# A change to a kernel

A Trainium2 kernel in raw Bass. Each change is traced through the code before it is run; then its result is given, and at the end why.

## The inputs

From the reference program:

~~~python
D_MODEL = 1024
BATCH = 1
SEQ = 256
DEPTH = 1
MEM_LEN = 256
HEAD_DIM = 64
LRU_WIDTH = D_MODEL // 2
LRU_BLOCKS = 8
LRU_BLOCK_W = LRU_WIDTH // LRU_BLOCKS
CONV_W = 4
LRU_C = 8.0
MOBA_HEADS = 4
MOBA_WIDTH = MOBA_HEADS * HEAD_DIM
MOBA_BLOCK = 256
MOBA_TOPK = 3
Q_CHUNK = 128
MEM_HEADS = 4
MEM_WIDTH = MEM_HEADS * HEAD_DIM
MIX_WIDTH = LRU_WIDTH + MOBA_WIDTH + MEM_WIDTH
IN_WIDTH = 2 * LRU_WIDTH + 3 * MOBA_WIDTH + MEM_WIDTH
D_FF = ((8 * D_MODEL // 3 + 127) // 128) * 128
NORM_EPS = 1e-6
DEPTH_2 = 2
CHUNK = 64
Q_BLOCK = 128
EPS = 1e-6
MAX_OFFSET = 4096
HG_HEADS = 4
HG_DK = 128
HG_DV = 128
HG_WIDTH = HG_HEADS * HG_DV
MLA_HEADS = 8
MLA_NOPE = 64
MLA_ROPE = 32
MLA_V = 64
MLA_Q_LORA = 384
MLA_KV_LORA = 256
MLA_DQK = MLA_NOPE + MLA_ROPE
MLA_WIDTH = MLA_HEADS * MLA_V
ROPE_BASE = 10000.0
N_EXPERTS = 16
N_GROUPS = 4
EXPERTS_PER_GROUP = N_EXPERTS // N_GROUPS
TOPK_GROUPS = 1
TOP_K = 2
D_EXPERT = 512
IN_COLS = int(sum(IN_SIZES))
_drawn_inputs = setup_inputs
def setup_inputs(seed=0):
    out = dict(first_inputs(seed))
    for name, value in second_inputs(seed + 1).items():
        if name != "x":
            out[name + "_2"] = value
    return out
def setup_inputs(seed=0):
    import zlib
    import numpy as np
    out = dict(_drawn_inputs(seed))
    spreads = {}
    factors = {'ffn1_norm': 3.167,
     'mix_norm': 4.784,
     'mem_norm': 8.0,
     'lru_a_b': 27.211,
     'lru_x_b': 21.348,
     'moba_q_norm': 6.528,
     'moba_k_norm': 4.124,
     'mem_q_norm': 5.165,
     'mem_k_norm': 8.0,
     'ffn2_norm': 3.191,
     'norm1_g_2': 4.068,
     'hg_lb_logits_2': 4.631,
     'hg_norm_g_2': 29.069,
     'q_norm_g_2': 21.704,
     'kv_norm_g_2': 19.268,
     'final_g_2': 8.724,
     'lru_conv_b': 3.359,
     'norm2_g_2': 8.0,
     'router_bias_2': 8.0}
    for name, (base, spread) in spreads.items():
        noise = np.random.default_rng([zlib.crc32(name.encode()), seed]).standard_normal(out[name].shape)
        drawn = base * np.exp(spread * noise) if base else spread * noise
        out[name] = __import__('jax').numpy.asarray(drawn.astype(out[name].dtype))
    for name, factor in factors.items():
        out[name] = (out[name] * factor).astype(out[name].dtype)
    return out
~~~

## The kernel

This version passes the check below. Parts that the changes do not touch are left out, as marked.

~~~python
from contextlib import ExitStack
import numpy as np
import concourse.bass as bass
from concourse import mybir
F32 = mybir.dt.float32
F32R = mybir.dt.float32r
I32 = mybir.dt.int32
U8 = mybir.dt.uint8
ALU = mybir.AluOpType
ACT = mybir.ActivationFunctionType
AX = mybir.AxisListType
P = 128
SEQ = 256
T = SEQ // P
D = 1024
KC = D // P
EPS = 1e-6
HD = 64
# ... lines 19 to 22 left out
LAYERS = 2
HGH, DK = 4, 128
QL, KVL, ROPE, NOPE, MV = 384, 256, 32, 64, 64
MH = 8
DQK = NOPE + ROPE
NE, NG, EPG, DE = 16, 4, 4, 512
CHUNK = 64
FB = 256
# ... lines 31 to 38 left out
ADA_EACH = (1, 3)
# ... lines 40 to 50 left out
def build(nc, a):
    ctx = ExitStack()
    with ctx:
# ... lines 54 to 57 left out
        bank = [ctx.enter_context(nc.psum_tensor(f"bank{i}", [P, 512], F32)) for i in range(8)]
        x = sb("x", [P, T, D])
        hT_at = nc.sbuf_base
        hT = sb("hT", [P, KC, SEQ])
        xn = sb("xn", [P, T, D])
        ring_at = nc.sbuf_base
        ring = sb("ring", [P, RING, TILE])
        small_a = sb("small_a", [P, 2, 512])
        small_b_at = nc.sbuf_base
        small_b = sb("small_b", [P, 2, 512])
        gbc = sb("gbc", [P, D])
        ident = sb("ident", [P, P])
# ... lines 70 to 72 left out
        modc = sb("modc", [P, LAYERS, 48])
# ... lines 74 to 76 left out
        stat = sb("stat", [P, 8, 32])
# ... lines 78 to 82 left out
        mla_mask = sb("mla_mask", [P, T, SEQ])
# ... lines 84 to 94 left out
        def view(at, *shape):
            n = int(np.prod(shape))
            assert at + n <= ARENA, (at, shape)
            v = arena[:, at:at + n]
            if len(shape) == 2:
                v = v.rearrange("p (a b) -> p a b", b=shape[1])
            if len(shape) == 3:
                v = v.rearrange("p (a b c) -> p a b c", b=shape[1], c=shape[2])
            if len(shape) == 4:
                v = v.rearrange("p (a b c d) -> p a b c d", b=shape[1], c=shape[2], d=shape[3])
            return v
# ... lines 106 to 117 left out
        hT_lo_l = rounded("hT_lo_l", 25152, KC, SEQ)
# ... lines 119 to 144 left out
        G = view(0, T, 2, D)
        hq = view(4096, HGH, SEQ)
        hk = view(5120, HGH, SEQ)
        hg = view(6144, HGH, SEQ)
        hf = view(7168, HGH, SEQ)
        cum = view(8192, HGH * SEQ)
# ... lines 151 to 167 stand in the diff
        oa_sq = view(9216, 1024)
        h_full = tuple(z[:, :, :].rearrange("p a b -> p (a b)").rearrange("p (k s) -> p k s", k=4) for z in (small_a, small_b))
        scr = small_b[:, :, :].rearrange("p a b -> p (a b)")
        hgate = xn[:, 0, :].rearrange("p (h s) -> p h s", h=HGH)
        vh = xn[:, 1, :].rearrange("p (t c) -> p t c", t=T)
        cb = view(0, NE, SEQ)
        sel = view(4096, NE, P)
        ep = view(6144, HGH * SEQ)
# ... lines 176 to 188 left out
        before = view(24096, P)
# ... lines 190 to 198 left out
        acc = bank[0:4]
        two = [b[:, :].rearrange("p (a c) -> p a c", a=2) for b in bank]
        rows, row_loads = {}, []
        def param(tile, name, ap, n):
            at = sum(v[2] for v in rows.values() if v[0] == tile)
# ... lines 204 to 229 left out
        def col(name, i=0, n=1):
            tile, at, _ = rows[name]
            return pcol[:, tile, at + i:at + i + n]
        stream, place, total = [], {}, 0
        def tile(name, src):
            nonlocal total
            stream.append((name, src))
            place[name] = total
            total += 1
# ... lines 239 to 250 left out
        def rws(w, r0, n):
            return w[bass.ds(r0, n * P), :].rearrange("(k p) n -> p k n", p=P)
# ... lines 253 to 272 left out
        for l in range(LAYERS):
# ... lines 274 to 276 left out
            for n in range(3):
                tile(f"misc{n}.{l}", cols(w2, 2048 + MISC_AT[n], FB))
            for n in range(2):
                tile(f"q_up{n}.{l}", cols(a["w_q_up_2"][l], n * QL, QL))
            tile(f"kv_up.{l}", cols(a["w_kv_up_2"][l], 0, 1024))
            for n in range(8):
                tile(f"gates{n}.{l}", cols(w2, 2048 + MISC + n * FB, FB))
# ... lines 284 to 292 stand in the diff
            expert_tiles(f"moe.{l}", by_expert(a["w_gate_2"][l]), by_expert(a["w_up_2"][l]), by_expert(a["w_down_2"][l]))
        class Signals(dict):
            def __missing__(self, name):
                self[name] = sem(name)
                return self[name]
# ... lines 298 to 337 left out
        def _(sp):
            sp.dma_start(x[:, :, :], a["x"][0].rearrange("(t p) d -> p t d", p=P)).then_inc(s["x_in"], 16)
            sp.wait_ge(s["zeroed"], 1)
            for tile_, at, n, ap in row_loads[1::3]:
                sp.dma_start(prow[at:at + n, tile_, :], ap).then_inc(s["rows_in_hw"], 16)
# ... lines 343 to 346 left out
            def load(pos, src, i=0):
# ... lines 348 to 351 left out
                sp.dma_start(dst, src).then_inc(ring_full[pos % RING], 16)
# ... lines 353 to 390 left out
            sp.dma_start(a["out"][0].rearrange("(t p) d -> p t d", p=P), xn[:, :, :]).then_inc(s["out_stored"], 16)
            sp.wait_ge(s["out_stored"], 16)
        @block.gpsimd
        def _(pool):
            done = [0]
            def link(ins):
                done[0] += 1
                ins.then_inc(s["pool_chain"], 1)
                pool.wait_ge(s["pool_chain"], done[0])
            pool.wait_ge(s["zeroed"], 1)
            for tile_, at, n, ap in row_loads[2::3]:
                pool.dma_start(prow[at:at + n, tile_, :], ap).then_inc(s["rows_in"], 16)
# ... lines 403 to 405 left out
            pool.affine_select(out=ident[:, :], in_=ident[:, :], compare_op=ALU.not_equal, fill=1.0,
                               base=0, pattern=[[-1, P]], channel_multiplier=1).then_inc(s["ident"], 1)
# ... lines 408 to 448 left out
        def _(act):
            A = act.activation
            def used(name):
                act.wait_ge(tiles_used, place[name] + 1)
# ... lines 453 to 467 left out
            def turn(run, dst, scale, bias):
                for k in range(KC // 2):
                    if k % 2 == 0:
                        act.wait_ge(s["xnT"], 4 * (run - 1) + k // 2 + 1)
                    src = bank[4 + k // 2][:, (k % 2) * SEQ:(k % 2 + 1) * SEQ]
# ... lines 473 to 553 left out
            def sparse(l):
                pos0 = place[f"moe.{l}"]
                def hi(q, i=0):
                    at = pos0 + q
# ... lines 558 to 638 left out
            def softmax_exp(event, run, src, dst, rows_, scale):
                act.wait_ge(s[event], run)
                for r in rows_:
                    ins = A(dst[:, r, :], src(r), ACT.Exp, bias=stat[:, 4, r:r + 1], scale=scale,
                            accum_out=stat[:, 5, r:r + 1])
# ... lines 644 to 687 left out
            A(v2[:, 0], two[2], ACT.Copy).then_inc(s["v_out"], 1)
# ... lines 689 to 705 left out
            for r in range(8):
                keys = SEQ if r % 2 else P
                ins = A(att_p[:, r, 0:keys], att_p[:, r, 0:keys], ACT.Exp, bias=stat[:, 4, r:r + 1], scale=HD ** -0.5,
                        accum_out=stat[:, 5, r:r + 1])
            ins.then_inc(s["att_exp"], 1)
            act.wait_ge(s["att_max"], 2)
            for r in range(8, 16):
                h, t = (r - 8) // 2, r % 2
                ins = A(att_p[:, r, :], S_BANK[1][2 * t + h % 2][:, (h // 2) * SEQ:(h // 2 + 1) * SEQ], ACT.Exp,
                        bias=stat[:, 4, r:r + 1], scale=HD ** -0.5, accum_out=stat[:, 5, r:r + 1])
# ... lines 716 to 723 left out
            A(mixT[:, 6:8, :], PT_BANK[1][0][:, :].rearrange("p (a c) -> p a c", a=2), ACT.Copy).then_inc(s["mix_heads"], 1)
            act.wait_ge(s["lru_m2"], 1)
            A(lt[:, :, :], lt[:, :, :], ACT.Sqrt, scale=2.0).then_inc(s["lru_mult"], 1)
            used(f"ada{ADA_SLABS - 1}.0")
            A(ada_rows, bank[0][:, :], ACT.Copy).then_inc(s["ada_rows"], 1)
# ... lines 729 to 731 left out
            for l in range(LAYERS):
# ... lines 733 to 746 left out
                ins.then_inc(s["hq"], 1)
# ... lines 748 to 775 left out
                for t in range(T):
                    for half in range(2):
                        src = bank[2 * t + half][:, :].rearrange("p (h c) -> p h c", h=4)
# ... lines 779 to 782 left out
                for n, L in enumerate(LEVELS):
# ... lines 784 to 786 left out
                    ins.then_inc(s["gates"], 1)
                    act.wait_ge(s["scans"], 8 * l + n + 1)
                    if n:
                        act.wait_ge(s["hy"], 8 * l + n)
                    m = HGH * SEQ // (2 * L)
                    dst = hf[:, :, :].rearrange("p h s -> p (h s)").rearrange("p (m two c) -> p m two c", two=2, c=L)
                    span = spans[n % 2].rearrange("p (m two c) -> p m two c", two=2, c=L)
                    after = cum.rearrange("p (m two c) -> p m two c", two=2, c=L) if L == CHUNK else span
                    A(dst[:, :, 1, :], after[:, :, 1, :], ACT.Exp)
# ... lines 796 to 826 stand in the diff
                A(xn_parts[0][:, :, :], xn[:, :, :], ACT.Copy).then_inc(s["xn_hi"], 1)
                act.wait_ge(s["logits"], run)
                A(rt[:, 0, :], bank[0][:, 0:T * NE], ACT.Sigmoid).then_inc(s["scores"], 1)
                act.wait_ge(s["fits"], run)
                fits_ = act.value_load(fits[0:1, 0:1], min_val=0, max_val=1)
# ... lines 832 to 840 left out
        def _(pe):
            mm, tr = pe.matmul, pe.transpose
# ... lines 843 to 845 left out
            def turn(run, rows_=xn):
                pe.wait_ge(s["xn"], 2 * run)
# ... lines 848 to 873 left out
            def by_token(name, out, x_lo):
                w = mix_parts(name)
                h_parts = (hT_hi, x_lo)
                for t in range(T):
                    for k in range(KC):
                        for m, (hp, wp) in enumerate(PARTS):
                            ins = mm(out[:, t * FB:(t + 1) * FB], h_parts[hp][:, k, t * P:(t + 1) * P], w[wp][:, k, :],
                                     start=k == 0 and m == 0, stop=k == KC - 1 and m == 2)
                ins.then_inc(tiles_used, 1)
# ... lines 883 to 891 left out
            def rows_product(pos, lhs, out, start, stop, i=0):
                landed(pos, i)
                w = slot_view(pos, 1024)
                for kk in range(2):
                    for t in range(T):
                        for half in range(2):
                            ins = mm(out[2 * t + half][:, :], lhs[:, kk, t * P:(t + 1) * P],
                                     w[:, kk, half * 512:(half + 1) * 512],
                                     start=start and kk == 0, stop=stop and kk == 1)
                ins.then_inc(tiles_used, 1)
            def every_token(l):
                pos0 = place[f"moe.{l}"]
                def rows(kind, e, out, kh, i=0):
                    at = pos0 + tile_of(kind, e)
# ... lines 906 to 1085 left out
            def ada(l, m, out):
                pos = place[f"ada{m}.{l}"]
                landed(pos)
                w = slot_view(pos, FB)
                row, half = m // 2, m % 2
                for k in range(KC):
                    g = 32 * (k % 4)
                    ins = mm(out[g:g + 32, half * FB:(half + 1) * FB], cpick[:, 12 + 32 * k - row:44 + 32 * k - row], w[:, k, :],
                             start=m == 0 and k < 4, stop=m >= ADA_SLABS - 2 and k >= 4, skip_group_check=True)
                ins.then_inc(tiles_used, 1)
            def ada_turn(l, out):
                pe.wait_ge(s["ada_rows"], l + 1)
                pe.wait_ge(s["small_in"], 1)
                for q in range(4):
                    ins = mm(out[:, 12 * q:12 * q + 12], ada_rows[:, q * P:(q + 1) * P], group_sum[:, :], start=True, stop=True)
                ins.then_inc(s["ada_turned"], 1)
# ... lines 1102 to 1173 left out
            for att in range(2):
                for t in range(T):
                    keys = P if att == 0 and t == 0 else SEQ
# ... lines 1177 to 1221 left out
            pe.wait_ge(s["mod"], 1)
            ffn("ffn2", n1, n1, 2)
            pe.wait_ge(s["x"], 6)
            for l in range(LAYERS):
# ... lines 1226 to 1235 left out
                pe.wait_ge(s["hq"], run)
# ... lines 1237 to 1249 left out
                for n in range(2):
# ... lines 1251 to 1253 left out
                    for t in range(T):
                        for k in range(3):
                            ins = mm(bank[4 + 2 * n + t][:, 0:QL], cT[:, k, t * P:(t + 1) * P], w[:, k, :],
                                     start=k == 0, stop=k == 2)
                    ins.then_inc(tiles_used, 1)
                pos = place[f"kv_up.{l}"]
# ... lines 1260 to 1358 stand in the diff
                for n in range(4):
                    rows_product(place[f"w_out{n}.{l}"], hT[:, 2 * n:2 * n + 2, :], acc, n == 0, n == 3)
                turn(6 + 2 * l)
                have_hT(6 + 2 * l)
                gate_rows(2 * l + 2)
# ... lines 1364 to 1400 left out
        def _(v):
            done = [0]
            def link(ins):
                done[0] += 1
                ins.then_inc(s["dve_chain"], 1)
                v.wait_ge(s["dve_chain"], done[0])
            ts, tt, stt, cp = v.tensor_scalar, v.tensor_tensor, v.scalar_tensor_tensor, v.tensor_copy
            M, AD = ALU.mult, ALU.add
            def used(name):
                v.wait_ge(tiles_used, place[name] + 1)
            roots = [0]
            def inverse_root(n, width, event=None):
                roots[0] += 1
                ts(stat[:, 1, 0:n], stat[:, 0, 0:n], 1.0 / width, EPS, M, AD).then_inc(s["ms"], 1)
# ... lines 1415 to 1420 left out
                if event:
                    ins.then_inc(s[event], 1)
                    v.wait_ge(s[event], squares[0])
# ... lines 1424 to 1426 left out
            def normalise_x():
# ... lines 1428 to 1431 left out
                ts(xn[:, 0, :], x[:, 0, :], stat[:, 3, 0:1], None, M).then_inc(s["xn"], 1)
# ... lines 1433 to 1441 left out
            def turn(run, dst, scale, bias):
                for k in range(KC // 2, KC):
                    if k % 2 == 0:
                        v.wait_ge(s["xnT"], 4 * (run - 1) + k // 2 + 1)
                    src = bank[4 + k // 2][:, (k % 2) * SEQ:(k % 2 + 1) * SEQ]
# ... lines 1447 to 1501 left out
            def ffn(name, n, base):
# ... lines 1503 to 1510 left out
                def product(i, c):
# ... lines 1512 to 1514 left out
                    tt(small_a[:, p, :], small_a[:, p, :], bank[5 + 2 * p][:, :], M).then_inc(s["product"], 1)
                def hidden(i, c):
                    p = c % 2
                    v.wait_ge(s["hid_hi"], 2 * i + (base + c + 1))
                    tt(hid_lo[:, p, :], small_a[:, p, :], hid_hi[:, p, :].bitcast(F32), ALU.subtract).then_inc(s["hidden"], 1)
# ... lines 1520 to 1537 left out
            def sparse(l):
# ... lines 1539 to 1552 left out
                def weights(e, i=0):
                    v.wait_ge(s["w_psum"], i + (NE * l + e + 1))
                    cp(w_slot, bank[4][:, 0:1]).then_inc(s["w_slot"], 1)
                def product(e, i=0):
# ... lines 1557 to 1559 left out
                    stt(hid, small_a[:, 0, :], w_slot, bank[5][:, :], M, M).then_inc(s["m_prod"], 1)
# ... lines 1561 to 1597 left out
                cp(sel_r[0:NE, :, :], ident[0:NE, 0:NE].unsqueeze(2).broadcast_to([NE, NE, P])).then_inc(s["posT"], 1)
                lo(3)
                v.wait_ge(s["pos_turned"], l + 1)
                cp(posT[0:NE, :], bank[0][0:NE, 0:SEQ]).then_inc(s["posT"], 1)
# ... lines 1602 to 1617 left out
            def add_gated_to_x():
                for t in range(T):
                    for half in range(2):
                        ins = tt(xn[:, t, half * 512:(half + 1) * 512], acc[2 * t + half][:, :],
                                 gbc[:, half * 512:(half + 1) * 512], M)
                    link(ins)
                    tt(x[:, t, :], x[:, t, :], xn[:, t, :], AD).then_inc(s["x"], 1)
# ... lines 1625 to 1631 stand in the diff
                v.wait_ge(s["mod"], l + 1)
            def gate_diag(l, c0):
                tt(diag[:, :, :], ident[:, :].unsqueeze(1).broadcast_to([P, KC, P]),
                   modc[:, l, c0:c0 + KC].unsqueeze(2).broadcast_to([P, KC, P]), M).then_inc(s["diag"], 1)
            def gate_copy(run, scale):
# ... lines 1637 to 1640 left out
            def negative_max(src, r0, n, scale):
                link(v.tensor_reduce(stat[:, 7, r0:r0 + n], src, AX.X, ALU.max))
                return ts(stat[:, 4, r0:r0 + n], stat[:, 7, r0:r0 + n], -scale, None, M)
# ... lines 1644 to 1651 left out
            normalise(memx, memn).then_inc(s["xn"], 2)
            v.wait_ge(s["prowT"], 1)
            cp(pcol[:, :, :].rearrange("p a b -> p (a b)"), bank[0][:, 0:2 * P])
            cp(abcol[:, :, :].rearrange("p a b -> p (a b)"), bank[1][:, 0:LAYERS * 48]).then_inc(s["pcol"], 1)
# ... lines 1656 to 1664 left out
            cp(qk4[:, 3, :], bank[1][:, :]).then_inc(s["qk_in"], 1)
# ... lines 1666 to 1670 left out
            tt(group_sum[:, :], group_sum[:, :], ident[:, 96:108], AD).then_inc(s["small_in"], 1)
# ... lines 1672 to 1719 left out
            cp(qk4[:, 2, :], bank[3][:, :]).then_inc(s["qk_in"], 1)
# ... lines 1721 to 1726 left out
            tt(rows_.rearrange("p (r c) -> p r c", c=HD), qk_flat.rearrange("p (r c) -> p r c", c=HD),
               stat[:, 3, 0:32].unsqueeze(2).broadcast_to([P, 32, HD]), M).then_inc(s["qkn"], 1)
# ... lines 1729 to 1732 left out
            for t in range(T):
                v.wait_ge(s["att_s"], t + 1)
                keys = SEQ if t else P
# ... lines 1736 to 1755 left out
            for att in range(2):
                v.wait_ge(s["att_exp"], att + 1)
                link(v.reciprocal(stat[:, 6, 8 * att:8 * att + 8], stat[:, 5, 8 * att:8 * att + 8]))
                for r in range(8 * att, 8 * att + 8):
                    keys = SEQ if r % 2 or att else P
# ... lines 1761 to 1791 left out
            scale = DK ** -0.5
            def before_layers():
# ... lines 1794 to 1812 left out
                cp(stat[:, 6, 0:1], stat[:, 7, 0:1]).then_inc(s["small_in"], 1)
                v.wait_ge(s["patterns"], 2)
                v.wait_ge(s["ident"], 1)
# ... lines 1816 to 1826 left out
            for l in range(LAYERS):
# ... lines 1828 to 1842 left out
                ts(hk[:, :, :], hf[:, :, :], -1.0, 1.0, M, AD).then_inc(s["hk"], 1)
# ... lines 1844 to 1877 left out
                ins.then_inc(s["rope"], 1)
                v.wait_ge(s["rope"], 2 * run - 1)
# ... lines 1880 to 1897 left out
                ins.then_inc(s["rope"], 1)
                v.wait_ge(s["hg"], run)
                v.wait_ge(s["hq"], run)
                g_flat = hg[:, :, :].rearrange("p h s -> p (h s)")
                def span(n, L):
# ... lines 1903 to 1911 left out
                    else:
                        src = cum.rearrange("p (h k c) -> p h k c", k=4, c=CHUNK)
# ... lines 1914 to 1918 left out
                        tt(dst[:, :, 3, :], src[:, :, 3, :], wide(end(2)), AD)
                        tt(dst[:, :, 1, :], src[:, :, 1, :], wide(end(1)), ALU.subtract)
                        link(tt(both, end(0), end(1), AD))
                        ins = tt(dst[:, :, 0, :], src[:, :, 0, :], wide(both), ALU.subtract)
                    ins.then_inc(s["scans"], 1)
                def add_level(n, mask):
                    v.wait_ge(s["level"], 9 * l + n + 1)
# ... lines 1926 to 1932 stand in the diff
                            ins = v.copy_predicated(attT[:, t], here, src)
                    ins.then_inc(s["level_added"], 1)
                    v.wait_ge(s["level_added"], 9 * l + n + 1)
                link(v.tensor_tensor_scan(cum, chunk_seg[:, :], g_flat, 0.0, M, AD))
                span(0, LEVELS[0])
                split(tiles[12])
                for n, L in enumerate(LEVELS):
                    if n + 1 < len(LEVELS):
                        span(n + 1, LEVELS[n + 1])
                    if n:
                        v.wait_ge(s["level"], 9 * l + n + 1)
# ... lines 1944 to 1947 left out
                    by = lambda z: z.rearrange("p (m two c) -> p m two c", two=2, c=L)
                    dec = by(hf[:, :, :].rearrange("p h s -> p (h s)"))
                    y = by(hy[:, :])
                    tt(y[:, :, 1, :], dec[:, :, 1, :], by(hq[:, :, :].rearrange("p h s -> p (h s)"))[:, :, 1, :], M)
                    tt(y[:, :, 0, :], dec[:, :, 0, :], by(hk[:, :, :].rearrange("p h s -> p (h s)"))[:, :, 0, :], M)\
# ... lines 1953 to 1964 stand in the diff
                link(v.tensor_reduce(stat[:, 0, 0:8], sq.rearrange("p (r c) -> p r c", c=P), AX.X, AD))
                inverse_root(8, DK)
                tt(oa_flat.rearrange("p (r c) -> p r c", c=P), oa_flat.rearrange("p (r c) -> p r c", c=P),
# ... lines 1968 to 2017 stand in the diff
                v.wait_ge(s["gbc"], 2 * l + 1)
                add_gated_to_x()
                v.wait_ge(s["x"], 8 + 4 * l)
                normalise_x()
                gate_diag(l, 40)
                turn(6 + 2 * l, hT, lambda k: scol[:, l, 1, k:k + 1], lambda k: modc[:, l, 24 + k:25 + k])
                gate_copy(2 * l + 2, 1.0)
                v.wait_ge(s["scores"], run)
# ... lines 2026 to 2061 left out
                tt(r(15), r(13), mx.unsqueeze(2).broadcast_to([P, T, NE]), M).then_inc(s["combine"], 1)
# ... lines 2063 to 2081 left out
                cp(offs, off_f[:, 1, :]).then_inc(s["routed"], 1)
# ... lines 2083 to 2087 left out
                with v.Else():
                    cp(sel[0:NE, :, :], ident[0:NE, 0:NE].unsqueeze(2).broadcast_to([NE, NE, P]))
                    v.wait_ge(s[f"full_pe.{l}"], 1)
                    cp(combT[:, :], bank[2][0:NE, 0:SEQ]).then_inc(s[f"full_dve.{l}"], 1)
# ... lines 2092 to 2106 left out
            v.wait_ge(s["xn"], 18)
            v.wait_ge(s["final_in"], 16)
            tt(xn[:, :, :], xn[:, :, :], fin.unsqueeze(1).broadcast_to([P, T, D]), M).then_inc(s["out_ready"], 1)
# ... lines 2110 to 2127 left out
~~~

## The check

Each version is built for the chip and then run in the instruction-level simulator with its race detector on. The run must end, and the outputs must be finite and agree with the reference within bounds. A version can fail by a data race, a semaphore race, a deadlock, NaN or inf, wrong values, a read of memory that it has not written, or a refusal by the build. The simulator fills memory that was never written with NaN and refuses most reads of bytes that still belong to an earlier tile.

## Change 1, to the kernel above

~~~diff
--- before.py
+++ after.py
@@ -151,17 +151,20 @@
         spans = (view(9216, HGH * SEQ), view(12800, HGH * SEQ))
         hy = view(10240, HGH * SEQ)
         attT = view(11264, 3, HGH, P)
-        mlp_p = view(4096, 16, SEQ)
-        mlp_pT = view(8192, 8, T, SEQ)
+        p_first = view(19008, MH, P)
+        p_second = view(16960, MH, SEQ)
+        pT_first = small_a[:, :, :].rearrange("p a (h c) -> p (a h) c", c=P)
+        pT_second = view(14336, MH, T, P)
         oaT = view(13312, HGH, SEQ)
         misc = view(14336, T, MISC)
         cT = view(15680, 5, SEQ)
         q96 = view(16960, T, MH, DQK)
         k96 = view(18496, T, MH, DQK)
         vm = view(20032, T, MH, MV)
-        qT96 = view(21056, MH, SEQ)
-        kT96 = view(23104, MH, SEQ)
-        ymT = view(14336, 4, SEQ)
+        qT96 = view(14336, MH, SEQ)
+        kT96 = tuple(z[:, :, :].rearrange("p a (h c) -> p (a h) c", c=SEQ) for z in (small_a, small_b))
+        ymT = small_b[:, :, :].rearrange("p a (h c) -> p (a h) c", c=SEQ)
+        T_BANK, P_BANK = bank[6:8], (bank[0], bank[2])
         merged = view(16960, T, D)
         diag = view(19008, KC, P)
         oa = view(8192, T, 512)
@@ -284,9 +287,9 @@
                 if l == 0:
                     ada_tiles(1, ADA_EACH[1] * n, ADA_EACH[1])
             for n in range(2):
+                tile(f"br_b{n}.{l}", rws(a["w_br_b_2"][l], n * FB, 2))
+            for n in range(2):
                 tile(f"br_a{n}.{l}", rws(a["w_br_a_2"][l], n * FB, 2))
-            for n in range(2):
-                tile(f"br_b{n}.{l}", rws(a["w_br_b_2"][l], n * FB, 2))
             for n in range(4):
                 tile(f"w_out{n}.{l}", rws(a["w_out_2"][l], n * FB, 2))
             by_expert = lambda w: w.rearrange("e (k p) n -> p e k n", p=P)
@@ -796,31 +799,45 @@
                     A(dst[:, :, 0, :], span[:, :, 0, :], ACT.Exp, scale=-1.0).then_inc(s["decay"], 1)
                     if n < 6:
                         split(tiles[13 + n])
+                    if n < 2:
+                        act.wait_ge(s["mla_qT"], 2 * l + n + 1)
+                        for b in range(2):
+                            ins = A(qT96[0:DQK, 4 * n + 2 * b:4 * n + 2 * b + 2, :],
+                                    T_BANK[b][0:DQK, :].rearrange("p (h c) -> p h c", h=2), ACT.Copy)
+                        ins.then_inc(s["qT_out"], 1)
+                    elif n < 4:
+                        act.wait_ge(s["mla_kT"], 2 * l + n - 1)
+                        for b in range(2):
+                            ins = A(kT96[n - 2][0:DQK, 2 * b:2 * b + 2, :],
+                                    T_BANK[b][0:DQK, :].rearrange("p (h c) -> p h c", h=2), ACT.Copy)
+                        ins.then_inc(s["kT_out"], 1)
+                    elif n < 7:
+                        act.wait_ge(s["mla_max"], 3 * l + n - 3)
+                        for h in (range(MH), range(4), range(4, MH))[n - 4]:
+                            p_, r = (p_first, h) if n == 4 else (p_second, MH + h)
+                            ins = A(p_[:, h, :], p_[:, h, :], ACT.Exp, bias=stat[:, 4, r:r + 1],
+                                    scale=DQK ** -0.5, accum_out=stat[:, 5, r:r + 1])
+                        ins.then_inc(s["mla_exp"], 1)
+                act.wait_ge(s["mla_pT"], 3 * l + 1)
+                for b in range(2):
+                    ins = A(pT_first[:, 4 * b:4 * b + 4, :], T_BANK[b][:, :].rearrange("p (h c) -> p h c", h=4), ACT.Copy)
+                ins.then_inc(s["pT_act"], 1)
                 if l == 0:
                     used(f"ada{ADA_SLABS - 1}.1")
                     A(ada_rows, bank[3][:, :], ACT.Copy).then_inc(s["ada_rows"], 1)
+                act.wait_ge(s["mla_pT"], 3 * l + 2)
+                for b in range(2):
+                    ins = A(pT_second[:, 2 * b:2 * b + 2], P_BANK[b][:, :].rearrange("p (h a c) -> p h a c", h=2, a=T), ACT.Copy)
+                ins.then_inc(s["pT_act"], 1)
                 root(next(roots))
-                act.wait_ge(s["mla_qT"], run)
-                for n in range(4):
-                    ins = A(qT96[0:DQK, 2 * n:2 * n + 2, :], two[n][0:DQK], ACT.Copy)
-                ins.then_inc(s["qT_out"], 1)
-                for t in range(T):
-                    act.wait_ge(s["mla_max"], T * l + t + 1)
-                    for r in range(8 * t, 8 * t + 8):
-                        ins = A(mlp_p[:, r, :], mlp_p[:, r, :], ACT.Exp, bias=stat[:, 4, r:r + 1],
-                                scale=DQK ** -0.5, accum_out=stat[:, 5, r:r + 1])
-                    ins.then_inc(s["mla_exp"], 1)
-                act.wait_ge(s["mla_pT"], run)
-                for h in range(4):
-                    ins = A(mlp_pT[:, h], two[h], ACT.Copy)
-                ins.then_inc(s["pT_act"], 1)
                 act.wait_ge(s["mla_pv"], run)
                 for n in range(2):
                     ins = A(ymT[:, 2 * n:2 * n + 2, :], two[n], ACT.Copy)
                 ins.then_inc(s["ymT"], 1)
-                act.wait_ge(s["mergedT"], run)
                 for k in range(KC // 2):
-                    ins = A(hT[:, k, :], bank[4 + k // 2][:, (k % 2) * SEQ:(k % 2 + 1) * SEQ], ACT.Copy)
+                    if k % 2 == 0:
+                        act.wait_ge(s["mergedT"], 4 * l + k // 2 + 1)
+                    ins = A(hT[:, k, :], acc[k // 2][:, (k % 2) * SEQ:(k % 2 + 1) * SEQ], ACT.Copy)
                 ins.then_inc(s["mT_act"], 1)
                 norm(next(roots), "x", 7 + 4 * l)
                 turn(6 + 2 * l, hT, lambda k: scol[:, l, 1, k:k + 1], lambda k: modc[:, l, 24 + k:25 + k])
@@ -1260,99 +1277,120 @@
                 rows_product(pos, cT[:, 3:5, :], bank[0:4], True, True)
                 pe.wait_ge(s["cT_out"], 2 * run)
                 pe.wait_ge(s["rope"], 2 * run)
-                for n in range(9):
-                    if n < 8:
-                        if n >= 3:
-                            pe.wait_ge(s["gates"], 8 * l + n - 2)
-                        by_token(f"gates{n}.{l}", bank[n % 3], hT_lo_l)
-                        if l == 0:
-                            for m in range(ADA_EACH[1] * n, ADA_EACH[1] * (n + 1)):
-                                ada(1, m, bank[3])
+                def mla_turn(half, src, event):
+                    for h in range(4 * half, 4 * half + 4):
+                        for t in range(T):
+                            ins = tr(T_BANK[h % 4 // 2][0:DQK, (h % 2) * SEQ + t * P:(h % 2) * SEQ + (t + 1) * P],
+                                     src[:, t, h, :], ident[:, :])
+                    ins.then_inc(s[event], 1)
+                def mla_scores(part):
+                    for h in (range(MH), range(4), range(4, MH))[part]:
+                        t, keys = (1, SEQ) if part else (0, P)
+                        at = (h % 4 if part else h) * keys
+                        ins = mm(T_BANK[at // 512][:, at % 512:at % 512 + keys], qT96[0:DQK, h, t * P:(t + 1) * P],
+                                 kT96[h // 4][0:DQK, h % 4, 0:keys], start=True, stop=True)
+                    ins.then_inc(s["mla_s"], 1)
+                def second_pT(half, out):
+                    for n in range(8):
+                        ins = tr(out[n // 4][:, (n % 4) * P:(n % 4 + 1) * P],
+                                 p_second[:, 4 * half + n // 2, (n % 2) * P:(n % 2 + 1) * P], ident[:, :])
+                    ins.then_inc(s["mla_pT"], 1)
+                def mla(n):
+                    if n < 2:
+                        if n:
+                            pe.wait_ge(s["qT_out"], 2 * l + 1)
+                        mla_turn(n, q96, "mla_qT")
+                    elif n < 4:
+                        if n == 2:
+                            pe.wait_ge(s["qT_out"], 2 * l + 2)
+                        else:
+                            pe.wait_ge(s["kT_out"], 2 * l + 1)
+                        mla_turn(n - 2, k96, "mla_kT")
+                    elif n < 7:
+                        if n == 4:
+                            pe.wait_ge(s["kT_out"], 2 * l + 2)
+                        else:
+                            pe.wait_ge(s["mla_max"], 3 * l + n - 4)
+                        mla_scores(n - 4)
+                    else:
+                        pe.wait_ge(s["mla_max"], 3 * l + 3)
+                        pe.wait_ge(s["mla_p"], 3 * l + 1)
+                        for h in range(MH):
+                            ins = tr(T_BANK[h // 4][:, (h % 4) * P:(h % 4 + 1) * P], p_first[:, h, :], ident[:, :])
+                        ins.then_inc(s["mla_pT"], 1)
+                for n in range(8):
+                    if n >= 3:
+                        pe.wait_ge(s["gates"], 8 * l + n - 2)
+                    by_token(f"gates{n}.{l}", bank[n % 3], hT_lo_l)
+                    if l == 0:
+                        for m in range(ADA_EACH[1] * n, ADA_EACH[1] * (n + 1)):
+                            ada(1, m, bank[3])
                     if n == 0:
                         pe.wait_ge(s["hk"], run)
                         pe.wait_ge(s["hq"], run)
-                        for t in range(T):
-                            for h in range(HGH):
-                                ins = mm(bank[4 + t][:, h * P:(h + 1) * P], hk[:, h, t * P:(t + 1) * P],
-                                         hq[:, h, t * P:(t + 1) * P], start=True, stop=True)
-                        ins.then_inc(s["level"], 1)
-                        continue
-                    pe.wait_ge(s["hy"], 8 * l + n)
-                    y = hy[:, :].rearrange("p (h s) -> p h s", h=HGH)
-                    if n < 8:
-                        if n >= 2:
-                            pe.wait_ge(s["level_added"], 9 * l + n - 1)
-                        for t in range(T):
-                            for h in range(HGH):
-                                ins = mm(bank[4 + 2 * (n % 2) + t][:, h * P:(h + 1) * P], y[:, h, t * P:(t + 1) * P],
-                                         y[:, h, t * P:(t + 1) * P], start=True, stop=True)
+                        left, right = hk, hq
                     else:
-                        pe.wait_ge(s["level_added"], 9 * l + n - 1)
+                        pe.wait_ge(s["hy"], 8 * l + n)
+                        pe.wait_ge(s["level_added"], 9 * l + n)
+                        left = right = hy[:, :].rearrange("p (h s) -> p h s", h=HGH)
+                    for t in range(T):
                         for h in range(HGH):
-                            ins = mm(bank[4][:, h * P:(h + 1) * P], y[:, h, 0:P], y[:, h, P:SEQ], start=True, stop=True)
+                            ins = mm(bank[4 + t][:, h * P:(h + 1) * P], left[:, h, t * P:(t + 1) * P],
+                                     right[:, h, t * P:(t + 1) * P], start=True, stop=True)
                     ins.then_inc(s["level"], 1)
+                    mla(n)
+                pe.wait_ge(s["hy"], 8 * l + 8)
+                pe.wait_ge(s["level_added"], 9 * l + 8)
+                y = hy[:, :].rearrange("p (h s) -> p h s", h=HGH)
+                for h in range(HGH):
+                    ins = mm(bank[4][:, h * P:(h + 1) * P], y[:, h, 0:P], y[:, h, P:SEQ], start=True, stop=True)
+                ins.then_inc(s["level"], 1)
+                pe.wait_ge(s["gates"], 8 * l + 7)
+                pe.wait_ge(s["mla_p"], 3 * l + 2)
+                second_pT(0, P_BANK)
                 pe.wait_ge(s["level_added"], 9 * l + 9)
                 vh_ = vh[:, :, :].rearrange("p t (h c) -> p t h c", h=HGH)
                 for h in range(HGH):
-                    mm(bank[6][:, h * P:(h + 1) * P], attT[:, 0, h, :], vh_[:, 0, h, :], start=True, stop=True)
+                    mm(bank[4][:, h * P:(h + 1) * P], attT[:, 0, h, :], vh_[:, 0, h, :], start=True, stop=True)
                 for h in range(HGH):
-                    mm(bank[7][:, h * P:(h + 1) * P], attT[:, 1, h, :], vh_[:, 1, h, :], start=True, stop=False)
-                    ins = mm(bank[7][:, h * P:(h + 1) * P], attT[:, 2, h, :], vh_[:, 0, h, :], start=False, stop=True)
+                    mm(bank[5][:, h * P:(h + 1) * P], attT[:, 1, h, :], vh_[:, 1, h, :], start=True, stop=False)
+                    ins = mm(bank[5][:, h * P:(h + 1) * P], attT[:, 2, h, :], vh_[:, 0, h, :], start=False, stop=True)
                 ins.then_inc(s["hg_o"], 1)
                 if l == 0:
-                    ada_turn(1, bank[5])
+                    ada_turn(1, bank[3])
+                pe.wait_ge(s["pT_act"], 2 * l + 1)
+                pe.wait_ge(s["mla_p"], 3 * l + 3)
+                second_pT(1, T_BANK)
                 pe.wait_ge(s["gates"], 8 * l + 8)
-                pe.wait_ge(s["rope"], 2 * run - 1)
-                for src, b0, ev in ((q96, 0, "mla_qT"), (k96, 4, "mla_kT")):
-                    if b0:
-                        pe.wait_ge(s["oa_rows"], run)
-                        pe.wait_ge(s["mod"], 2)
-                    for h in range(MH):
-                        for t in range(T):
-                            ins = tr(bank[b0 + h // 2][0:DQK, (h % 2) * SEQ + t * P:(h % 2) * SEQ + (t + 1) * P],
-                                     src[:, t, h, :], ident[:, :])
-                    ins.then_inc(s[ev], 1)
-                pe.wait_ge(s["qT_out"], run)
-                pe.wait_ge(s["kT_out"], run)
+                pe.wait_ge(s["pT_act"], 2 * l + 2)
+                pe.wait_ge(s["pT_dve"], run)
+                for h in range(MH):
+                    o, at = (h % 2) * MV, (h // 2 % 2) * SEQ
+                    out = bank[h // 4][o:o + MV, at:at + SEQ]
+                    mm(out[:, 0:P], vm[:, 0, h, :], pT_first[:, h, :], start=True, stop=True)
+                    for kb in range(T):
+                        ins = mm(out[:, P:SEQ], vm[:, kb, h, :], pT_second[:, h, kb, :], start=kb == 0, stop=kb == T - 1)
+                ins.then_inc(s["mla_pv"], 1)
+                pe.wait_ge(s["ymT"], run)
+                pe.wait_ge(s["mod"], 2)
+                rows_product(place[f"br_b0.{l}"], ymT[:, 0:2, :], acc, True, False)
+                pe.wait_ge(s["oa_rows"], run)
                 for h in range(HGH):
                     for t in range(T):
                         ins = tr(bank[4 + h // 2][:, (h % 2) * SEQ + t * P:(h % 2) * SEQ + (t + 1) * P],
                                  oa[:, t, h * P:(h + 1) * P], ident[:, :])
                 ins.then_inc(s["oaT"], 1)
-                for t in range(T):
-                    if t:
-                        pe.wait_ge(s["mla_max"], T * l + t)
-                    for h in range(MH):
-                        ins = mm(bank[h // 2][:, (h % 2) * SEQ:(h % 2 + 1) * SEQ], qT96[0:DQK, h, t * P:(t + 1) * P],
-                                 kT96[0:DQK, h, :], start=True, stop=True)
-                    ins.then_inc(s["mla_s"], 1)
+                rows_product(place[f"br_b1.{l}"], ymT[:, 2:4, :], acc, False, True)
                 pe.wait_ge(s["oaT_out"], run)
-                pe.wait_ge(s["mla_p"], run)
-                for h in range(MH):
-                    for t in range(T):
-                        for kb in range(T):
-                            ins = tr(bank[h][:, kb * SEQ + t * P:kb * SEQ + (t + 1) * P],
-                                     mlp_p[:, t * 8 + h, kb * P:(kb + 1) * P], ident[:, :])
-                ins.then_inc(s["mla_pT"], 1)
-                pe.wait_ge(s["pT_act"], run)
-                pe.wait_ge(s["pT_dve"], run)
-                for h in range(MH):
-                    for kb in range(T):
-                        o = (h % 2) * MV
-                        ins = mm(bank[h // 4][o:o + MV, (h // 2 % 2) * SEQ:(h // 2 % 2 + 1) * SEQ],
-                                 vm[:, kb, h, :], mlp_pT[:, h, kb, :], start=kb == 0, stop=kb == T - 1)
-                ins.then_inc(s["mla_pv"], 1)
                 for n in range(2):
                     rows_product(place[f"br_a{n}.{l}"], oaT[:, 2 * n:2 * n + 2, :], bank[4:8], n == 0, n == 1)
-                pe.wait_ge(s["ymT"], run)
-                for n in range(2):
-                    rows_product(place[f"br_b{n}.{l}"], ymT[:, 2 * n:2 * n + 2, :], acc, n == 0, n == 1)
-                pe.wait_ge(s["merged"], run)
-                for k in range(KC):
-                    for t in range(T):
-                        ins = tr(bank[4 + k // 2][:, (k % 2) * SEQ + t * P:(k % 2) * SEQ + (t + 1) * P],
+                for t in range(T):
+                    pe.wait_ge(s["merged"], T * l + t + 1)
+                    for k in range(KC):
+                        ins = tr(acc[k // 2][:, (k % 2) * SEQ + t * P:(k % 2) * SEQ + (t + 1) * P],
                                  merged[:, t, k * P:(k + 1) * P], ident[:, :])
-                ins.then_inc(s["mergedT"], 1)
+                        if t and k % 2:
+                            ins.then_inc(s["mergedT"], 1)
                 pe.wait_ge(s["mT_act"], run)
                 pe.wait_ge(s["mT_dve"], run)
                 gate_rows(2 * l + 1)
@@ -1625,7 +1663,7 @@
             def modulation(l):
                 v.wait_ge(s["ada_turned"], l + 1)
                 by_chunk = lambda z: z.rearrange("p (r q) -> p q r", q=4)
-                link(tt(by_chunk(modc[:, l, :]), bank[5 if l else 0][:, 0:48].rearrange("p (q r) -> p q r", r=12),
+                link(tt(by_chunk(modc[:, l, :]), bank[3 if l else 0][:, 0:48].rearrange("p (q r) -> p q r", r=12),
                         by_chunk(abcol[:, l, :]), AD))
                 stt(scol[:, l, 0, :], modc[:, l, 8:16], 1.0, col("n1", 8 * l, 8), AD, M)
                 stt(scol[:, l, 1, :], modc[:, l, 32:40], 1.0, col("n2", 8 * l, 8), AD, M).then_inc(s["mod"], 1)
@@ -1926,7 +1964,7 @@
                     m = level_mask[:, mask, :].unsqueeze(1).broadcast_to([P, HGH, P])
                     here = level_mask[:, mask, :].bitcast(I32).unsqueeze(1).broadcast_to([P, HGH, P])
                     for t in range(T):
-                        src = bank[4 + 2 * (n % 2) + t][:, :].rearrange("p (h c) -> p h c", h=HGH)
+                        src = bank[4 + t][:, :].rearrange("p (h c) -> p h c", h=HGH)
                         if n == 0:
                             ins = tt(attT[:, t], src, m, M)
                         else:
@@ -1953,12 +1991,40 @@
                         .then_inc(s["hy"], 1)
                     if n < 6:
                         split(tiles[13 + n])
+                    if 4 <= n < 7:
+                        v.wait_ge(s["mla_s"], 3 * l + n - 3)
+                        if n == 4:
+                            scores, r0 = p_first, 0
+                            for b in range(2):
+                                ins = tt(p_first[:, 4 * b:4 * b + 4, :], T_BANK[b][:, :].rearrange("p (h c) -> p h c", h=4),
+                                         mla_mask[:, 0:1, 0:P].broadcast_to([P, 4, P]), AD)
+                        else:
+                            h0 = 4 * (n - 5)
+                            scores, r0 = p_second[:, h0:h0 + 4, :], MH + h0
+                            for b in range(2):
+                                ins = tt(p_second[:, h0 + 2 * b:h0 + 2 * b + 2, :],
+                                         T_BANK[b][:, :].rearrange("p (h c) -> p h c", h=2),
+                                         mla_mask[:, 1:2, :].broadcast_to([P, 2, SEQ]), AD)
+                        link(ins)
+                        negative_max(scores, r0, MH if n == 4 else 4, DQK ** -0.5).then_inc(s["mla_max"], 1)
+                    if n >= 5:
+                        v.wait_ge(s["mla_exp"], 3 * l + n - 4)
+                        h0, r0, width = ((0, 0, MH), (0, MH, 4), (4, MH + 4, 4))[n - 5]
+                        p_ = p_first if n == 5 else p_second
+                        link(v.reciprocal(stat[:, 6, r0:r0 + width], stat[:, 5, r0:r0 + width]))
+                        for h in range(width):
+                            ins = ts(p_[:, h0 + h, :], p_[:, h0 + h, :], stat[:, 6, r0 + h:r0 + h + 1], None, M)
+                        ins.then_inc(s["mla_p"], 1)
                 v.wait_ge(s["level"], 9 * l + 9)
                 cp(attT[:, 2], bank[4][:, :].rearrange("p (h c) -> p h c", h=HGH)).then_inc(s["level_added"], 1)
                 v.wait_ge(s["hg_o"], run)
                 for t in range(T):
-                    ins = ts(oa[:, t, :], bank[6 + t][:, :], scale, None, M)
+                    ins = ts(oa[:, t, :], bank[4 + t][:, :], scale, None, M)
                 link(ins)
+                v.wait_ge(s["mla_pT"], 3 * l + 3)
+                for b in range(2):
+                    ins = cp(pT_second[:, 4 + 2 * b:6 + 2 * b], T_BANK[b][:, :].rearrange("p (h a c) -> p h a c", h=2, a=T))
+                ins.then_inc(s["pT_dve"], 1)
                 sq = oa_sq[:, :]
                 oa_flat = oa[:, :, :].rearrange("p t c -> p (t c)")
                 link(tt(sq, oa_flat, oa_flat, M))
@@ -1968,50 +2034,31 @@
                    stat[:, 3, 0:8].unsqueeze(2).broadcast_to([P, 8, P]), M).then_inc(s["oa_rows"], 1)
                 if l == 0:
                     modulation(1)
-                v.wait_ge(s["mla_kT"], run)
-                for n in range(4):
-                    ins = cp(kT96[0:DQK, 2 * n:2 * n + 2, :].rearrange("p h s -> p (h s)"), bank[4 + n][0:DQK, :])
-                ins.then_inc(s["kT_out"], 1)
                 v.wait_ge(s["hgate"], run)
                 v.wait_ge(s["oaT"], run)
                 for h in range(HGH):
                     ins = stt(oaT[:, h, :], bank[4 + h // 2][:, (h % 2) * SEQ:(h % 2 + 1) * SEQ], col("hgn", 4 * l + h),
                               hgate[:, h, :], M, M)
                 ins.then_inc(s["oaT_out"], 1)
-                for t in range(T):
-                    v.wait_ge(s["mla_s"], T * l + t + 1)
-                    for n in range(4):
-                        ins = tt(mlp_p[:, 8 * t + 2 * n:8 * t + 2 * n + 2, :],
-                                 bank[n][:, :].rearrange("p (h c) -> p h c", h=2),
-                                 mla_mask[:, t:t + 1, :].broadcast_to([P, 2, SEQ]), AD)
-                    link(ins)
-                    negative_max(mlp_p[:, 8 * t:8 * t + 8, :], 8 * t, 8, DQK ** -0.5).then_inc(s["mla_max"], 1)
-                v.wait_ge(s["mla_exp"], T * (l + 1))
-                link(v.reciprocal(stat[:, 6, 0:16], stat[:, 5, 0:16]))
-                for r in range(16):
-                    ins = ts(mlp_p[:, r, :], mlp_p[:, r, :], stat[:, 6, r:r + 1], None, M)
-                ins.then_inc(s["mla_p"], 1)
-                v.wait_ge(s["mla_pT"], run)
-                for h in range(4, MH):
-                    ins = cp(mlp_pT[:, h].rearrange("p a b -> p (a b)"), bank[h][:, :])
-                ins.then_inc(s["pT_dve"], 1)
-                used(f"br_a1.{l}")
-                for t in range(T):
-                    for half_ in range(2):
-                        c = slice(half_ * 512, half_ * 512 + 512)
-                        ins = stt(merged[:, t, c], G[:, t, 0, c], 1.0, bank[4 + 2 * t + half_][:, :], AD, M)
-                link(ins)
+                v.wait_ge(s["oaT_out"], run)
                 used(f"br_b1.{l}")
                 for t in range(T):
                     for half_ in range(2):
                         c = slice(half_ * 512, half_ * 512 + 512)
                         ins = stt(xn[:, t, c], G[:, t, 1, c], 1.0, acc[2 * t + half_][:, :], AD, M)
                 link(ins)
-                tt(merged[:, :, :], merged[:, :, :], xn[:, :, :], AD).then_inc(s["merged"], 1)
+                used(f"br_a1.{l}")
+                for t in range(T):
+                    for half_ in range(2):
+                        c = slice(half_ * 512, half_ * 512 + 512)
+                        ins = stt(merged[:, t, c], G[:, t, 0, c], 1.0, bank[4 + 2 * t + half_][:, :], AD, M)
+                    link(ins)
+                    tt(merged[:, t, :], merged[:, t, :], xn[:, t, :], AD).then_inc(s["merged"], 1)
                 gate_diag(l, 16)
-                v.wait_ge(s["mergedT"], run)
                 for k in range(KC // 2, KC):
-                    ins = cp(hT[:, k, :], bank[4 + k // 2][:, (k % 2) * SEQ:(k % 2 + 1) * SEQ])
+                    if k % 2 == 0:
+                        v.wait_ge(s["mergedT"], 4 * l + k // 2 + 1)
+                    ins = cp(hT[:, k, :], acc[k // 2][:, (k % 2) * SEQ:(k % 2 + 1) * SEQ])
                 ins.then_inc(s["mT_dve"], 1)
                 gate_copy(2 * l + 1, 0.5)
                 used(f"w_out3.{l}")
~~~

### Trace

1. The hunks, in order.
   - Views: `p_first` 19008–20032, `p_second` 16960–19008, `pT_second` and `qT96` both 14336–16384. `pT_first` is `small_a`, `kT96` is `small_a` and `small_b`, `ymT` is `small_b`. `T_BANK` is banks 6, 7 and `P_BANK` is banks 0, 2.
   - Stream: the `br_b` tiles come before the `br_a` tiles.
   - ACT: the MLA copies and exps move into the level loop; P copies follow it; `mergedT` is waited four times per layer, reading `acc`.
   - PE: levels use banks 4, 5 only; `mla(n)` follows each level; PV and the products are reordered.
   - DVE: `modulation(1)` reads bank 3; `add_level` reads bank 4+t; masking, maxima and normalising join the loop; `merged` counts twice per layer.

2. Views. `q96` is 16960–18496, `k96` 18496–20032, `vm` 20032–21056, `misc` 14336–15680, `cT` 15680–16960. `qT96` therefore lies on `misc` and `cT`. Can ACT overwrite them too early? The PE reads of `cT` (q_up, kv_up) precede `mla_turn`. PE also passes `pe.wait_ge(s["rope"], 2 * run)` first, so the rope work is over. ACT writes only after `mla_qT`, so the order holds.

   `p_first` covers the tail of `k96`, and `p_second` covers `q96` and the head of `k96`. DVE writes them after `mla_s`, which PE raises after all the transposes. `vm` starts exactly where `p_first` ends. `small_a` and `small_b` each hold 1024 words per partition, which is 4×256 or 8×128, as the rearranges need. Whether an omitted line uses `scr` during the loop is not shown.

3. Transposes, l=0. `mla(0)` puts heads 0–3 in banks 6, 7: index `h % 4 // 2` gives 0,0,1,1, with columns `(h%2)*256 + t*128`. ACT n=0 waits `mla_qT` ≥ 1 and copies each bank to two heads. `mla(1)` waits `qT_out` ≥ 1; `mla(2)` waits 2; `mla(3)` waits `kT_out` ≥ 1; `mla(4)` waits 2. Every reuse of banks 6, 7 follows its reader.

   Are all of `k96`'s bytes written by n=2? The key rope is covered by `rope`. The copies of kv_up's banks stand before ACT's level loop, and ACT is strict FIFO by the Trainium skill's TensorE page, so `qT_out` = 2 comes from later work on that queue. This closes if those omitted lines are the writers.

4. Levels. PE level n now waits `hy` ≥ 8l+n and `level_added` ≥ 9l+n, so level n−1 must have been added. DVE iteration n waits `level` ≥ 9l+n+1 for n≥1 and raises `hy` 8l+n+1 at its end. A cycle would exist if the add of level n−1 came only after waiting for level n.

   The call to `add_level` is in omitted lines. The printed end of the loop has no add between the `hy` increment and the wait for `9 * l + 9`, and the final `cp` serves only level 8. All eight adds therefore fall inside the eight iterations, before `hy`. One add of level n per iteration n fits, and then level n+1 finds both counts ready. A one-step lag cannot be excluded from the text, so some risk remains here.

5. Scores and softmax, n=4 to 7. PE `mla(4)` writes heads 0–7 at `h*128`, filling banks 6, 7. DVE n=4 raises `hy` 5 first, then waits `mla_s` ≥ 1 and raises `mla_max` 1. ACT n=4 has already raised its decay before waiting `mla_max` ≥ 1; it then raises `mla_exp` 1.

   At n=5, PE waits `mla_max` ≥ 1, so banks 6, 7 are free, and scores heads 0–3 at 256 columns each. DVE raises `mla_max` 2, then waits `mla_exp` ≥ 1, and `mla_p` becomes 1. ACT n=5 waits `mla_max` 2. At n=6, the counts are `mla_s` 3, `mla_max` 3, `mla_exp` ≥ 2, `mla_p` 2. At n=7, DVE waits `mla_exp` ≥ 3 from ACT n=6 and raises `mla_p` 3. For l=1 each is offset by 3. No iteration waits on something behind its own later increment.

   Stat slots: r=h for the first tile and r=8+h for the second. Exp, reciprocal and scaling use the same r, and `link` separates the DVE dependencies.

6. P transposes. `mla(7)` waits `mla_max` 3 and `mla_p` 1, then fills banks 6, 7. ACT copies them to `pT_first`, over `kT96[0]`, whose last PE reads precede `mla_pT` 1. `second_pT(0, P_BANK)` waits `gates` ≥ 8l+7. Gate n uses bank n%3, so gate 6 (bank 0) and gate 5 (bank 2) have been read, while bank 1 holds gate 7 and is avoided. `second_pT(1, T_BANK)` waits `pT_act` ≥ 2l+1 and `mla_p` 3. `pT_second` replaces `qT96` after all its reads, and both copy layouts `(h a c)` match column n = 2·head + kb.

   Do ACT and PE block each other? ACT order is `pT_act` 1, `ada_rows`, the wait for `mla_pT` 2, then `root`. PE gives `mla_pT` 2 before `ada_turn` wants `ada_rows`. DVE reaches `inverse_root` only after `mla_pT` 3, which PE can reach. No cycle.

7. `hg_o` output and modulation. Bank 4 is rewritten after `level_added` 9l+9; bank 5's level 7 has been added by then. `ada_turn(1, bank[3])` follows ACT's copy of bank 3, and DVE reads `bank[3 if l else 0]`. PE waits `mod` ≥ 2 before `acc` touches bank 3. Where `ada_rows` lies is not shown.

8. PV. PE waits `gates` 8l+8, `pT_act` 2l+2 and `pT_dve` run, so banks 0, 1 are free. The first tile has one complete group in columns 0–127. The second opens with `start=kb == 0` and adds kb=1 directly after. By the PSUM page of the Trainium skill a start clears only bits in the bank and quadrants, so finished sums keep their data; no group is open when another starts. Dropping keys 128–255 for the first tile needs a causal `mla_mask`, whose fill is not printed. The copy to `ymT` puts heads 2j, 2j+1 in chunk j, matching `rws(..., n * FB, 2)`.

9. Products and merge. PE consumes br_b0, br_b1, br_a0, br_a1, the new stream order, so `used(...)` counts agree. Between br_b0 and br_b1 the transposes go to banks 4, 5, leaving the open groups in 0–3 intact. They wait `oa_rows`, after DVE has read 4, 5. br_a uses 4–7 after `oaT_out` and `pT_dve`.

   DVE reads `acc` into `xn` and links before `merged`. For l=1 the counts are 3, 4, as `T * l + t + 1` waits. PE then overwrites `acc`. `mergedT` rises at t=1 for k=1,3,5,7; ACT waits 4l+1, 4l+2 and DVE 4l+3, 4l+4. A reader starts on a finished bank while PE is in later banks, so no bank is shared. `merged` covers `p_second` and `diag` covers `p_first`, both long since transposed. `gate_rows` still waits `mT_act` and `mT_dve`.

10. Legality. ACT and DVE read PSUM and write SBUF; nothing new is on GpSimd. Partition starts are 0, or 0/64 for PV outputs. The semaphores in these hunks each rise from one engine, so no wait can be met by a rival increment.

11. Forecast: no printed line yields a fault. The riskiest access is `pT_second` over `qT96`, closed by PE issuing every score matmul before the `mla_pT` increments that ACT and DVE await. The leading residual risk is the omitted place of `add_level` against the tighter `level_added` wait, followed by unseen users of `small_a` and `small_b`. The change is expected to pass.

Verdict before the run: it passes the check (chance of passing: 80 in 100).

### Result

The version passed the check. It also gave the right result on a Trainium2 chip.

## Why change 1 passed

A near version failed with a data race:

~~~text
PsumBankConflict: PSUM bank conflict (core 0): PE WRITE(bank6) and the earlier DVE READ(bank6) both use PSUM bank 6, partitions 0-31, and nothing orders them: the earlier instruction is DVE instruction #665 and engine PE is only synchronized with DVE instructions through #664.
Prior Instruction I-9949 : DVE TensorScalarPtr out=[dt.float32@sb_arena_set+17984:[[27200, 128], [1, 512]]] in=[dt.float32@sb_arena_set+2048:[[27200, 128], [1, 512]], 1, dt.float32@bank6_set:[[512, 128], [1, 512]]] op0=AluOpType.add reverse0=False op1=AluOpType.mult reverse1=False apply_transpose=False is_tensor_scalar_addr=False is_scalar_tensor_tensor=True is_tensor_tensor_scan=False negate_second_output=False 
[cut]
~~~

From that version to this one:

~~~diff
--- before.py
+++ after.py
@@ -838,5 +838,5 @@
                     if k % 2 == 0:
                         act.wait_ge(s["mergedT"], 4 * l + k // 2 + 1)
-                    ins = A(hT[:, k, :], bank[4 + k // 2][:, (k % 2) * SEQ:(k % 2 + 1) * SEQ], ACT.Copy)
+                    ins = A(hT[:, k, :], acc[k // 2][:, (k % 2) * SEQ:(k % 2 + 1) * SEQ], ACT.Copy)
                 ins.then_inc(s["mT_act"], 1)
                 norm(next(roots), "x", 7 + 4 * l)
@@ -1388,5 +1388,5 @@
                     pe.wait_ge(s["merged"], T * l + t + 1)
                     for k in range(KC):
-                        ins = tr(bank[4 + k // 2][:, (k % 2) * SEQ + t * P:(k % 2) * SEQ + (t + 1) * P],
+                        ins = tr(acc[k // 2][:, (k % 2) * SEQ + t * P:(k % 2) * SEQ + (t + 1) * P],
                                  merged[:, t, k * P:(k + 1) * P], ident[:, :])
                         if t and k % 2:
@@ -2059,5 +2059,5 @@
                     if k % 2 == 0:
                         v.wait_ge(s["mergedT"], 4 * l + k // 2 + 1)
-                    ins = cp(hT[:, k, :], bank[4 + k // 2][:, (k % 2) * SEQ:(k % 2 + 1) * SEQ])
+                    ins = cp(hT[:, k, :], acc[k // 2][:, (k % 2) * SEQ:(k % 2 + 1) * SEQ])
                 ins.then_inc(s["mT_dve"], 1)
                 gate_copy(2 * l + 1, 0.5)
~~~

The weak spot is the split `merged` handoff. DVE now raises `merged` after each tile, so PE begins transposing at `pe.wait_ge(s["merged"], T * l + t + 1)` with t=0, while DVE may still be reading banks 6 and 7 for t=1.

The near version wrote those transposes to `bank[4 + k // 2]`; k=4 lands in bank 6. The message names DVE #665. Its arena output 17984 is `merged[:, 1, 0:512]` (16960+1024) and its input 2048 is `G[:, 1, 0]`, so it is the t=1 read of bank 6. PE was synchronized only through #664, which fits the t=0 add that raises `merged`. The PE instruction is cut; it is likely the k=4, t=0 transpose.

This version writes `acc[k // 2]`, banks 0–3. DVE read all four into `xn` and passed `link(ins)` before either `merged` increment, so one count is enough. The readers moved to `acc` too, and `mT_act` and `mT_dve` still guard them.

The kernel before the change also used banks 4–7, safely: its single `merged` increment followed both tiles' reads. The message supplies the ordering rule; the PSUM page says two engines on one bank and quadrant collide. The chip run of this version was right; no chip run of the near version is shown.

The trace in hindsight. Step 9 decided it: "DVE reads `acc` into `xn` and links before `merged`", then PE overwrites `acc`, with counts 3 and 4 for l=1 and `mergedT` raised per finished bank. The near version lacked that ordering for the banks that its transposes overwrote. Step 11 ranked `pT_second` over `qT96` as riskiest, although the near run failed at the merged transposes.

Two details of the trace are false on recount, and neither bears on the verdict. Step 1 lists under ACT that `mergedT` is waited four times per layer, but ACT waits it twice and DVE twice, as step 9 has it. Step 4 puts the `hy` increment at the end of DVE's iteration, but `split` follows it for n < 6 and the MLA work follows it from n=4 on, as step 5 has it for n=4.

Steps 2, 3, 4, 7 and 8 rested partly on left-out lines: users of `scr`, the kv_up copies, the place of `add_level`, where `ada_rows` lies, and the fill of `mla_mask`. The pass settles that none of these broke the checked run.

To carry over. When one completion count is split per tile, check that every PSUM bank the consumer writes on the strength of the first count alone was fully read before that count, not merely the banks of the first tile.
